# A change to a kernel

A Trainium2 kernel in Tile for eight cores. Each change is traced through the code before it is run; then its result is given, and at the end why.

## The inputs

From the reference program:

~~~python
D_MODEL = 2048
BATCH = 1
SEQ = 256
DEPTH = 2
N_A = DEPTH // 2
N_B = DEPTH - N_A
DIFF_HEADS = 16
DIFF_HEAD_DIM = D_MODEL // DIFF_HEADS // 2
DIFF_V_DIM = 2 * DIFF_HEAD_DIM
SB_HEADS = 16
SB_HEAD_DIM = D_MODEL // SB_HEADS
D_FF = -(-8 * D_MODEL // (3 * 256)) * 256
N_BUCKETS = 32
MAX_DISTANCE = 128
Q_BLOCK = 128
RMS_EPS = 1e-5
kernel_name = "yoco_diff_stickbreaking_trunk"
_drawn_inputs = setup_float32
def setup_float32(seed: int = 0) -> dict:
    key = jax.random.key(0)
    ks = jax.random.split(key, 20)
    D, F = D_MODEL, D_FF
    f32 = jnp.float32
    def w(k, shape, fan_in):
        return jax.random.normal(k, shape, f32) * (fan_in ** -0.5)
    def gain(k, shape):
        return 1.0 + 0.02 * jax.random.normal(k, shape, f32)
    return {
        "x": jax.random.normal(ks[0], (BATCH, SEQ, D), f32),
        "rel_bias": 0.5 * jax.random.normal(ks[1], (N_BUCKETS, DIFF_HEADS), f32),
        "attn_norm_g": gain(ks[2], (DEPTH, D)),
        "ffn_norm_g": gain(ks[3], (DEPTH, D)),
        "diff_w_qkv": w(ks[4], (N_A, D, 3 * D), D),
        "diff_w_o": w(ks[5], (N_A, D, D), D),
        "diff_lambda_q1": 0.1 * jax.random.normal(ks[6], (N_A, DIFF_HEAD_DIM), f32),
        "diff_lambda_k1": 0.1 * jax.random.normal(ks[7], (N_A, DIFF_HEAD_DIM), f32),
        "diff_lambda_q2": 0.1 * jax.random.normal(ks[8], (N_A, DIFF_HEAD_DIM), f32),
        "diff_lambda_k2": 0.1 * jax.random.normal(ks[9], (N_A, DIFF_HEAD_DIM), f32),
        "diff_subln_g": gain(ks[10], (N_A, DIFF_V_DIM)),
        "kv_norm_g": gain(ks[11], (D,)),
        "sb_w_kv": w(ks[12], (D, 2 * D), D),
        "sb_w_q": w(ks[13], (N_B, D, D), D),
        "sb_w_o": w(ks[14], (N_B, D, D), D),
        "ffn_w_gate": w(ks[15], (DEPTH, D, F), D),
        "ffn_w_up": w(ks[16], (DEPTH, D, F), D),
        "ffn_w_down": w(ks[17], (DEPTH, F, D), F),
        "final_norm_g": gain(ks[18], (D,)),
    }
def setup_float32(seed=0):
    import zlib
    import numpy as np
    out = dict(_drawn_inputs(seed))
    spreads = {}
    factors = {'ffn_norm_g': 3.427,
     'diff_lambda_q1': 2.866,
     'diff_lambda_k2': 8.0,
     'diff_subln_g': 3.328,
     'kv_norm_g': 18.65,
     'final_norm_g': 8.072}
    for name, (base, spread) in spreads.items():
        noise = np.random.default_rng([zlib.crc32(name.encode()), seed]).standard_normal(out[name].shape)
        drawn = base * np.exp(spread * noise) if base else spread * noise
        out[name] = __import__('jax').numpy.asarray(drawn.astype(out[name].dtype))
    for name, factor in factors.items():
        out[name] = (out[name] * factor).astype(out[name].dtype)
    return out
def setup_inputs():
    return {k: jnp.asarray(v).astype(jnp.bfloat16) for k, v in setup_float32(0).items()}
~~~

## The kernel

This version passes the check below.

~~~python
import math
import ml_dtypes
import numpy as np
import concourse.bass as bass
from concourse import mybir
AF = mybir.ActivationFunctionType
OP = mybir.AluOpType
AX = mybir.AxisListType
F32 = mybir.dt.float32
BF = mybir.dt.bfloat16
FH = mybir.dt.float16
ET = mybir.EngineType
MESH = ("core_a", "core_b", "hbm")
GROUPS = [list(range(8))]
EPS = 1e-5
SC = 2.0 ** -5
BIG = -1.0e30
N_BUCKETS = 32
MAX_DISTANCE = 128
def input_shard_spec():
    col3 = (None, None, MESH)
    return {
        "rel_bias": (None, MESH),
        "ffn_norm_g": (None, MESH),
        "final_norm_g": (MESH,),
        "diff_w_o": col3,
        "sb_w_q": col3,
        "sb_w_o": col3,
        "ffn_w_gate": col3,
        "ffn_w_up": col3,
    }
def _bucket(n):
    max_exact = N_BUCKETS // 2
    n = np.maximum(n, 0)
    nf = np.maximum(n, 1).astype(np.float32)
    large = max_exact + (
        np.log(nf / np.float32(max_exact)).astype(np.float32)
        / np.float32(math.log(MAX_DISTANCE / max_exact))
        * np.float32(N_BUCKETS - max_exact)
    ).astype(np.int32)
    large = np.minimum(large, N_BUCKETS - 1)
    return np.where(n < max_exact, n, large)
def _bias_table():
    rel = 255 - np.arange(384)
    tab = np.zeros((33, 384), np.float32)
    b = _bucket(rel)
    for i in range(384):
        if rel[i] >= 0:
            tab[b[i], i] = 1.0
        else:
            tab[32, i] = BIG
    return tab
def kernel(tc, ins, outs):
    nc = tc.nc
    x = ins["x"]
    out = outs[0]
    pid = nc.sync.partition_id()
    tabs = np.zeros((128, 3, 128), np.float32)
    tabs[:, 0, :] = np.eye(128)
    tabs[:, 1, :] = np.eye(128)[::-1]
    qi = np.arange(128)
    tabs[:, 2, :] = np.where(qi[None, :] < qi[:, None], 0.0, BIG)
    tabs_d = nc.inline_tensor(tabs.astype(ml_dtypes.bfloat16), name="tabs")
    bias_d = nc.inline_tensor(_bias_table().astype(ml_dtypes.bfloat16), name="bias_onehot")
    prev_dma = []
    window = [790000]
    def wload(dst, src):
        d = nc.sync.dma_start(out=dst, in_=src)
        ahead = 0
        for p, size in reversed(prev_dma):
            if ahead >= window[0]:
                tc.add_manual_dep(
                    d.ins,
                    p.ins.name,
                    mybir.DependencyInfo(mybir.DependencyClass.Sync, mybir.DependencyReason.DATA),
                    reason="bounded prefetch",
                )
                break
            ahead += size
        prev_dma.append((d, 2 * int(np.prod(dst.shape))))
        return d
    with (
        tc.tile_pool(name="const", bufs=1) as cp,
        tc.tile_pool(name="weights", bufs=1) as wp,
        tc.tile_pool(name="gather", bufs=1) as gp,
        tc.tile_pool(name="work", bufs=2) as kp,
        tc.tile_pool(name="dram", bufs=1, space=bass.MemoryType.DRAM) as dp,
        tc.tile_pool(name="psum", bufs=1, space=bass.MemoryType.PSUM) as pp,
        tc.manual_schedule(engines={ET.PE, ET.SP, ET.DVE, ET.Activation, ET.Pool}),
    ):
        og = [gp.tile([128, 8, 256], FH, name=f"og{t}") for t in range(2)]
        hg = [gp.tile([128, 8, 128], F32, name=f"hg{t}") for t in range(2)]
        stats = [gp.tile([128, 3, 8], F32, name=f"stats{t}") for t in range(2)]
        ag = [[gp.tile([128, 8, n, 128], FH, name=f"ag{i}{t}") for i, n in enumerate((2, 2, 2))] for t in range(2)]
        fg = [gp.tile([128, 8, 129], F32, name=f"fg{t}") for t in range(2)]
        parts = [ag[t][0][:].rearrange("p r n f -> p r (n f)") for t in range(2)]
        kvg = [fg[t][:, :, 0:128] for t in range(2)]
        early = wp.tile([128, 6, 2048], BF, name="early", tag="wd")
        xn = [early[:, t] for t in range(2)]
        xT = early[:, 2:4].rearrange("p a n -> p (a n)").bitcast(FH).rearrange("p (j n) -> p j n", j=16)
        junk = early[:, 4]
        shared = [b[:] for t in range(2) for b in (og[t], hg[t], stats[t], *ag[t], fg[t])]
        def load_xn(t):
            for hf in range(2):
                C = slice(hf * 1024, hf * 1024 + 1024)
                wload(xn[t][:, C], x[0, t * 128:(t + 1) * 128, C])
        tabs_b = cp.tile([128, 3, 128], BF, name="tabs_b")
        bias_b = cp.tile([33, 384], BF, name="bias_b")
        nc.scalar.dma_start(out=bias_b[:], in_=bias_d[:])
        load_xn(0)
        grow = cp.tile([32, 128], BF, name="grow")
        grow2 = cp.tile([64, 128], BF, name="grow2")
        rb = cp.tile([33, 2], BF, name="rb")
        warm = cp.tile([128, 128], BF, name="warm")
        nc.vector.memset(warm[:], 1.0)
        nc.vector.memset(rb[:], 1.0)
        nc.vector.memset(grow[:], 0.0)
        nc.gpsimd.memset(grow2[:], 0.0)
        ag_ = ins["attn_norm_g"]
        fg_ = ins["ffn_norm_g"]
        nc.scalar.dma_start(out=rb[0:32, :], in_=ins["rel_bias"][:, :])
        nc.scalar.dma_start(out=tabs_b[:], in_=tabs_d[:])
        nc.scalar.dma_start(out=grow[0:16, :], in_=ag_[0].rearrange("(a b) -> a b", b=128))
        w_qkv = ins["diff_w_qkv"][0].rearrange("(j p) n -> p j n", p=128)
        wqkv0 = [wp.tile([128, 16, 256], BF, name=f"wqkv0_{i}") for i in range(3)]
        def load_cols(w, src, off, n):
            st = 16 // n
            for q in range(n):
                js = slice(q * st, (q + 1) * st)
                wload(w[:, js, :], src[:, js, off])
        def load_qkv(i):
            load_cols(wqkv0[i], w_qkv, bass.ds(pid * 256 + 2048 * i, 256), 2)
        xs = cp.tile([128, 2, 256], BF, name="xs")
        lamv = cp.tile([128, 4, 64], BF, name="lamv")
        gfin = cp.tile([128, 256], BF, name="gfin")
        load_qkv(1)
        load_qkv(0)
        load_qkv(2)
        load_xn(1)
        wload(xs[:], x[0].rearrange("(t p) n -> p t n", p=128)[:, :, bass.ds(pid * 256, 256)])
        for i, n in enumerate(("q1", "k1", "q2", "k2")):
            nc.gpsimd.dma_start(out=lamv[:, i, :], in_=ins[f"diff_lambda_{n}"][:, :].to_broadcast([128, 64]))
        def late_loads():
            rows = lambda ap: ap.rearrange("(a b) -> a b", b=128)
            nc.gpsimd.dma_start(out=grow2[0:2, :], in_=rows(fg_[0]))
            nc.gpsimd.dma_start(out=grow2[2:4, :], in_=rows(fg_[1]))
            nc.gpsimd.dma_start(out=grow2[4:5, :], in_=ins["diff_subln_g"][:, :])
            nc.gpsimd.dma_start(out=grow2[5:21, :], in_=rows(ins["kv_norm_g"][:]))
            nc.gpsimd.dma_start(out=grow2[21:37, :], in_=rows(ag_[1]))
            nc.gpsimd.dma_start(
                out=gfin[:], in_=ins["final_norm_g"][:].rearrange("(a b) -> a b", a=1).to_broadcast([128, 256])
            )
        full = slice(0, 256)
        def load_o(src, name, tag):
            w = wp.tile([128, 16, 256], BF, name=name, tag=tag)
            load_cols(w, src[0].rearrange("(j p) n -> p j n", p=128), full, 4)
            return w
        wg1 = wp.tile([128, 16, 768], BF, name="wg1")
        wg2 = wp.tile([128, 16, 640], BF, name="wg2")
        def load_gu(layer):
            g = ins["ffn_w_gate"][layer].rearrange("(j p) n -> p j n", p=128)
            u = ins["ffn_w_up"][layer].rearrange("(j p) n -> p j n", p=128)
            for w, d0, src, lo, hi, n in (
                (wg2, 0, u, 0, 256, 4),
                (wg1, 0, g, 0, 320, 4),
                (wg2, 256, g, 320, 704, 8),
                (wg1, 320, u, 256, 704, 8),
            ):
                load_cols(w[:, :, d0:d0 + hi - lo], src, slice(lo, hi), n)
        def load_down0():
            d = ins["ffn_w_down"][0]
            for lo, hi, i in ((0, 256, 0), (320, 448, 2), (448, 704, 3)):
                n = (hi - lo) // 128
                for k in range(n):
                    wload(wdl[:, i + k, :], d[bass.ds(pid * 704 + lo + 128 * k, 128), :])
            wload(wdl[0:64, 5, :], d[bass.ds(pid * 704 + 256, 64), :])
        def load_down1():
            d = ins["ffn_w_down"][1].rearrange("(r f) n -> r f n", r=8)
            mine = bass.ds(pid * 256, 256)
            for r in range(8):
                wload(wd[:, r, 0:2], d[r, 0:256, mine].rearrange("(i p) n -> p i n", p=128))
                wload(wd[:, r, 2:5], d[r, 320:704, mine].rearrange("(i p) n -> p i n", p=128))
            dx = ins["ffn_w_down"][1].rearrange("(s e f) n -> e f s n", e=2, f=704)
            for e in range(2):
                wload(wdx[e * 64:(e + 1) * 64], dx[e, 256:320, :, mine])
        wo0 = load_o(ins["diff_w_o"], "wo0", "wo0")
        load_gu(0)
        def load_l1():
            w_kv = ins["sb_w_kv"][:, :].rearrange("(j p) n -> p j n", p=128)
            wk1 = wp.tile([128, 16, 256], BF, name="wk1", tag="wqkv0_1")
            wv1 = wp.tile([128, 16, 256], BF, name="wv1", tag="wqkv0_2")
            load_cols(wk1, w_kv, bass.ds(pid * 256, 256), 4)
            wq1 = load_o(ins["sb_w_q"], "wq1", "wqkv0_0")
            load_cols(wv1, w_kv, bass.ds(pid * 256 + 2048, 256), 4)
            return wk1, wv1, wq1
        identb, flipb, maskb = tabs_b[:, 0, :], tabs_b[:, 1, :], tabs_b[:, 2, :]
        identf_t = cp.tile([128, 128], F32, name="identf")
        identf = identf_t[:]
        idsc = cp.tile([128, 128], F32, name="idsc")
        identh_t = cp.tile([128, 128], FH, name="identh")
        identh = identh_t[:]
        onesb = cp.tile([128, 1], BF, name="onesb")
        nc.vector.memset(onesb[:], 1.0)
        mhalf = cp.tile([128, 4], F32, name="mhalf")
        nc.vector.memset(mhalf[:], -0.5)
        zer = cp.tile([128, 256], F32, name="zer")
        nc.gpsimd.memset(zer[:], 0.0)
        hv, sq, rgs = [None, None], [None, None], [None, None]
        qz = cp.tile([128, 2, 2, 2, 128], FH, name="qz")
        nc.vector.memset(qz[:], 0.0)
        actl = [cp.tile([128, 6, 128], FH, name=f"actl{t}") for t in range(2)]
        asx = [cp.tile([128, 2, 128], FH, name=f"asx{t}") for t in range(2)]
        for t in range(2):
            nc.gpsimd.memset(asx[t][:], 0.0)
            nc.gpsimd.memset(actl[t][64:128, 5, :], 0.0)
        kT = cp.tile([128, 2, 256], FH, name="kT")
        vN = [cp.tile([128, 256], FH, name=f"vN{t}") for t in range(2)]
        kT1 = cp.tile([128, 2, 256], FH, name="kT1")
        qT1 = cp.tile([128, 2, 256], FH, name="qT1")
        vN1 = [cp.tile([128, 256], FH, name=f"vN1{t}") for t in range(2)]
        gcol = cp.tile([128, 64], F32, name="gcol")
        hank = cp.tile([128, 2, 256], BF, name="hank")
        nlam = cp.tile([128, 1], F32, name="nlam")
        def mmt():
            return pp.tile([128, 512], F32, name="mm", tag="mm", bufs=3)
        def tpt(dt, n):
            return pp.tile([128, n], dt, name="tp", tag="tp", bufs=2)
        def sct():
            return pp.tile([128, 512], F32, name="sc", tag="sc", bufs=2)
        def avt():
            return av_bank[:, 0:256]
        av_bank = pp.tile([128, 512], F32, name="av_bank")
        wmp = av_bank[:, 256:384]
        def setup_small():
            ps = tpt(BF, 32)
            nc.tensor.transpose(ps[:], grow[:], identb[0:32, 0:32])
            nc.vector.tensor_scalar_mul(gcol[:, 0:16], ps[:, 0:16], SC)
        def setup_g2():
            ps = tpt(BF, 64)
            nc.tensor.transpose(ps[:], grow2[:], identb[0:64, 0:64])
            nc.scalar.activation(gcol[:, 16:20], ps[:, 0:4], AF.Copy, scale=SC)
            nc.scalar.activation(gcol[:, 20:21], ps[:, 4:5], AF.Copy, scale=0.8)
            nc.scalar.copy(gcol[:, 21:53], ps[:, 5:37])
        def setup_bias():
            ps = mmt()
            nc.tensor.matmul(ps[0:2, 0:384], lhsT=rb[:], rhs=bias_b[:], start=True, stop=True)
            cb = cp.tile([2, 384], BF, name="cb")
            nc.vector.tensor_copy(cb[:], ps[0:2, 0:384])
            for m in range(2):
                row = cb[m:m + 1, 0:256]
                src = bass.AP(tensor=row.tensor, offset=row.offset, ap=[list(row.ap[0]), [1, 128], [1, 256]])
                nc.gpsimd.dma_start(out=hank[:, m, :], in_=src)
        def warmup(n):
            for _ in range(n):
                nc.tensor.matmul(wmp, lhsT=warm[:], rhs=warm[:], start=True, stop=True)
        def setup_lam():
            lp = cp.tile([128, 2, 64], F32, name="lp")
            nc.gpsimd.tensor_tensor(lp[:, 0, :], lamv[:, 0, :], lamv[:, 1, :], op=OP.mult)
            nc.gpsimd.tensor_tensor(lp[:, 1, :], lamv[:, 2, :], lamv[:, 3, :], op=OP.mult)
            ls = cp.tile([128, 2], F32, name="ls")
            for i in range(2):
                nc.scalar.activation(lp[:, i, :], lp[:, i, :], AF.Copy, accum_out=ls[:, i:i + 1])
            le = cp.tile([128, 2], F32, name="le")
            nc.scalar.activation(le[:], ls[:], AF.Exp)
            lam_init = 0.8 - 0.6 * math.exp(-0.3 * 0)
            nc.gpsimd.tensor_tensor(nlam[:], le[:, 1:2], le[:, 0:1], op=OP.subtract)
            nc.gpsimd.tensor_scalar(nlam[:], nlam[:], -lam_init, None, op0=OP.add)
        def rsqrt(ss, eps, name, n=1):
            r = kp.tile([128, n], F32, name=f"r{name}", tag=f"r{name}")
            if eps is not None:
                nc.gpsimd.tensor_scalar(ss, ss, eps, None, op0=OP.add)
            nc.gpsimd.tensor_tensor(r[:], ss, mhalf[:, 0:n], op=OP.pow)
            return r
        def bcast(r, name):
            ps = tpt(F32, 128)
            nc.tensor.matmul(ps[:], lhsT=r[:, 0:1].to_broadcast([128, 128]), rhs=identf, start=True, stop=True)
            rbc = kp.tile([128, 128], F32, name=f"rbc{name}", tag="rbc", bufs=4)
            nc.scalar.copy(rbc[:], ps[:])
            return rbc
        def bc2(ap, n):
            return ap.unsqueeze(1).to_broadcast([ap.shape[0], n, ap.shape[1]])
        def pair(ap):
            return ap.rearrange("p (a b) -> p a b", a=2)
        class Link:
            def __init__(self, cc):
                self.cc, self.n = cc, 0
            def send(self, dst, src, pat="R p f -> S p R f"):
                sem = self.cc.sems[self.n]
                self.n += 1
                inc = self.cc.remote_dma_broadcast_einops(dst, src, remote_sem=sem, repeat=pat)
                self.cc.wait_inc(sem, inc, acquire=[dst])
            def exchange(self, dst, src):
                sem = self.cc.sems[self.n]
                self.n += 1
                inc = self.cc.remote_dma_broadcast_einops(dst, src, remote_sem=sem, rearrange="R p S f -> S p R f")
                self.cc.wait_inc(sem, inc, acquire=[dst])
        link = [None]
        def send(*a):
            link[0].send(*a)
        def proj_T(w, rhs_of, ps, n=1, mid=None):
            st = 16 // n
            for q in range(n):
                for m in range(2):
                    for j in range(q * st, (q + 1) * st):
                        nc.tensor.matmul(
                            ps[:, m * 128:(m + 1) * 128],
                            lhsT=w[:, j, m * 128:(m + 1) * 128],
                            rhs=rhs_of(j),
                            start=j == 0 and m == 0,
                            stop=j == 15 and m == 1,
                        )
                    if mid and m == 0 and q == n - 1:
                        mid()
        def proj_N(w, lhs_of, ps, mid=None):
            for j in range(16):
                if mid and j == 8:
                    mid()
                nc.tensor.matmul(ps[:, 0:256], lhsT=lhs_of(j), rhs=w[:, j, :], start=j == 0, stop=j == 15)
        rx, rxb = [None, None], [None, None]
        def xpose(t, groups, on_act=()):
            T = slice(t * 128, (t + 1) * 128)
            for q in groups:
                ps = tpt(BF, 512)
                for i in range(4):
                    j = q * 4 + i
                    nc.tensor.transpose(ps[:, i * 128:(i + 1) * 128], xn[t][:, j * 128:(j + 1) * 128], identb)
                if q in on_act:
                    for i in range(4):
                        j = q * 4 + i
                        nc.scalar.activation(
                            xT[:, j, T], ps[:, i * 128:(i + 1) * 128], AF.Copy, scale=gcol[:, j:j + 1]
                        )
                else:
                    nc.vector.tensor_tensor(
                        xT[:, q * 4:q * 4 + 4, T],
                        ps[:].rearrange("p (a b) -> p a b", a=4),
                        gcol[:, q * 4:q * 4 + 4].unsqueeze(2).to_broadcast([128, 4, 128]),
                        op=OP.mult,
                    )
                if t == 0 and q < 3:
                    warmup(2)
        def xstat(t):
            ss = kp.tile([128, 2], F32, name="ssx")
            sc = 2048.0 ** -0.5 / 32.0
            nc.scalar.activation(junk[:, 0:1024], xn[t][:, 0:1024], AF.Square, scale=sc, accum_out=ss[:, 0:1])
            if t == 0:
                nc.scalar.activation(junk[:, 1024:], xn[t][:, 1024:], AF.Square, scale=sc, accum_out=ss[:, 1:2])
            else:
                nc.vector.tensor_tensor_reduce(
                    junk[:, 1024:2048], xn[t][:, 1024:2048], xn[t][:, 1024:2048], sc * sc, 0.0,
                    OP.mult, OP.add, ss[:, 1:2],
                )
            s1 = kp.tile([128, 1], F32, name="ssx1")
            nc.gpsimd.tensor_scalar(s1[:], ss[:, 0:1], ss[:, 1:2], EPS / 1024.0, op0=OP.add, op1=OP.add)
            rx[t] = rsqrt(s1[:], None, f"x{t}")
        def resid():
            for t in range(2):
                ps = tpt(BF, 256)
                for c in range(2):
                    nc.tensor.transpose(ps[:, c * 128:(c + 1) * 128], xs[:, t, c * 128:(c + 1) * 128], identb)
                hv[t] = kp.tile([128, 2, 128], F32, name=f"hTx{t}", tag=f"hT{t}", bufs=2)
                nc.scalar.copy(hv[t][:], pair(ps[:]))
        def gained(t, g0):
            rg = kp.tile([128, 2, 128], F32, name=f"rg{t}", tag=f"rg{t}", bufs=1)
            for c in range(2):
                nc.scalar.activation(rg[:, c, :], hv[t][:, c, :], AF.Copy, scale=gcol[:, g0 + c:g0 + c + 1])
            rgs[t] = rg
        kq = {}
        def k0_mm(t, mid=None):
            kq["k"] = mmt()
            proj_T(wqkv0[1], lambda j: xT[:, j, t * 128:(t + 1) * 128], kq["k"], 2 - t, mid)
        def k0_out(t):
            rxb[t] = bcast(rx[t], f"x{t}")
            nc.vector.tensor_tensor(
                kT[:, :, t * 128:(t + 1) * 128], pair(kq["k"][:, 0:256]), bc2(rxb[t][:], 2), op=OP.mult
            )
        def q0_mm(t, mid=None):
            kq["q"] = mmt()
            proj_T(wqkv0[0], lambda j: xT[:, j, t * 128:(t + 1) * 128], kq["q"], 2 - t, mid)
        def q0_out(t):
            ps = kq["q"]
            for s in range(2):
                P = slice(64 * s, 64 * s + 64)
                nc.vector.scalar_tensor_tensor(
                    qz[P, t, :, s, :], pair(ps[P, 0:256]), 0.125, bc2(rxb[t][P, :], 2), op0=OP.mult, op1=OP.mult
                )
        def v0(t):
            ps = mmt()
            proj_N(wqkv0[2], lambda j: xT[:, j, t * 128:(t + 1) * 128], ps)
            nc.scalar.activation(vN[t][:], ps[:, 0:256], AF.Copy, scale=rx[t][:])
        a_sb = [[None, None], [None, None]]
        pend = {}
        def scores0_a(t):
            n = 128 * (t + 1)
            vs, es = [], []
            for m in range(2):
                ps = sct()
                v = ps[:].rearrange("p (s k) -> p s k", s=2)[:, :, 0:n]
                vs.append(v)
                for s in range(2):
                    nc.tensor.matmul(v[:, s, :], lhsT=flipb, rhs=hank[:, m, 256 - n:256], start=True, stop=False)
                    nc.tensor.matmul(v[:, s, :], lhsT=qz[:, t, m, s, :], rhs=kT[:, m, 0:n], start=False, stop=True)
                nmx = kp.tile([128, 2], F32, name="nmx")
                nc.vector.reduce_max(nmx[:], v, axis=AX.X, negate=True)
                e = kp.tile([128, 2, 256], F32, name="esm")
                sm = kp.tile([128, 2], F32, name="sm")
                for s in range(2):
                    nc.scalar.activation(
                        e[:, s, 0:n], v[:, s, :], AF.Exp, bias=nmx[:, s:s + 1], accum_out=sm[:, s:s + 1]
                    )
                es.append((e, sm))
            pend["s", t] = es
        def scores0_b(t):
            n = 128 * (t + 1)
            es = kp.tile([128, 2], F32, name="eps_s")
            for m in range(2):
                e, sm = pend["s", t][m]
                rs = kp.tile([128, 2], F32, name="rs")
                nc.vector.reciprocal(rs[:, 0:1], sm[:, 1:2])
                nc.vector.scalar_tensor_tensor(
                    rs[:, 1:2], rs[:, 0:1], sm[:, 0:1], nlam[:], op0=OP.mult, op1=OP.mult
                )
                a = kp.tile([128, 256], FH, name="a_sb", tag="a_sb", bufs=4)
                nc.vector.scalar_tensor_tensor(
                    a[:, 0:n], e[:, 1, 0:n], rs[:, 1:2], e[:, 0, 0:n], op0=OP.mult, op1=OP.add
                )
                nc.gpsimd.tensor_scalar(
                    es[:, m:m + 1], sm[:, 0:1], sm[:, 0:1], EPS, op0=OP.mult, op1=OP.mult
                )
                a_sb[t][m] = a
            pend["e", t] = es
        def transpose_a(t, m):
            aT = kp.tile([128, 2, 128], FH, name="aT", tag="aT", bufs=3)
            ps = tpt(FH, 256)
            for kb in range(t + 1):
                nc.tensor.transpose(
                    ps[:, kb * 128:(kb + 1) * 128], a_sb[t][m][:, kb * 128:(kb + 1) * 128], identh
                )
            nc.scalar.copy(aT[:, 0:t + 1, :], ps[:, 0:128 * (t + 1)].rearrange("p (a b) -> p a b", b=128))
            return aT
        def av0_t(t, fill=0):
            aTs = pend["aT", t] = []
            for m in range(2):
                aTs.append(transpose_a(t, m))
                warmup(fill)
        def av0_m(t):
            aTs = pend["aT", t]
            ps = avt()
            ss = kp.tile([128, 2], F32, name="sso")
            junk = kp.tile([128, 2, 128], BF, name="junko")
            for m in range(2):
                M = slice(m * 128, (m + 1) * 128)
                for kb in range(t + 1):
                    nc.tensor.matmul(
                        ps[:, M], lhsT=aTs[m][:, kb, :], rhs=vN[kb][:, M], start=kb == 0, stop=kb == t
                    )
                nc.scalar.activation(junk[:, m, :], ps[:, M], AF.Square, scale=128.0 ** -0.5, accum_out=ss[:, m:m + 1])
            nc.gpsimd.tensor_tensor(ss[:], ss[:], pend["e", t][:], op=OP.add)
            pend["o", t] = (ps, rsqrt(ss[:], None, f"o{t}", n=2))
        def av0_b(t):
            ps, r = pend["o", t]
            on = kp.tile([128, 256], FH, name="on")
            pt = tpt(FH, 256)
            for m in range(2):
                M = slice(m * 128, (m + 1) * 128)
                nc.vector.tensor_scalar_mul(on[:, M], ps[:, M], r[:, m:m + 1])
                nc.tensor.transpose(pt[:, M], on[:, M], identh)
            osend = kp.tile([128, 256], FH, name="osend", tag="osend")
            nc.scalar.activation(osend[:], pt[:], AF.Copy, scale=gcol[:, 20:21])
            send(og[t][:], osend[:])
        def square_h(hT):
            sq = kp.tile([128, 2, 128], BF, name="sq")
            nc.scalar.activation(sq[:], hT[:], AF.Square, scale=2048.0 ** -0.5 / 32.0)
            return sq
        def send_stat(t, i, sq):
            st = tpt(F32, 4)
            for c in range(2):
                nc.tensor.matmul(st[:, 0:1], lhsT=sq[:, c, :], rhs=onesb[:], start=c == 0, stop=c == 1)
            sm = kp.tile([128, 1], F32, name="stat", tag="stat", bufs=3)
            nc.scalar.copy(sm[:], st[:, 0:1])
            send(stats[t][:, i, :], sm[:], "R p o -> S p (R o)")
        def recv_r(hs, name):
            ss = kp.tile([128, 1], F32, name="ssr")
            j8 = kp.tile([128, 8], F32, name="j8")
            nc.scalar.activation(j8[:], hs, AF.Copy, bias=EPS / 8192.0, accum_out=ss[:])
            return rsqrt(ss[:], None, name)
        def hcol(g, j):
            return g[:, j // 2, (j % 2) * 64:(j % 2) * 64 + 64].bitcast(FH)
        def new_msg(t):
            m = kp.tile([128, 128], F32, name=f"msg{t}", tag=f"msg{t}")
            return m, m[:].bitcast(FH)
        def oproj(t, w, g0, name, mid=None):
            ps = mmt()
            proj_T(w, lambda j: og[t][:, j // 2, (j % 2) * 128:(j % 2) * 128 + 128], ps, 1, mid)
            mw, msg = new_msg(t)
            for c in range(2):
                C = slice(c * 128, (c + 1) * 128)
                nc.vector.scalar_tensor_tensor(
                    msg[:, C], ps[:, C], gcol[:, g0 + c:g0 + c + 1], rgs[t][:, c, :], op0=OP.mult, op1=OP.add
                )
            send(hg[t][:], mw[:])
            hT = kp.tile([128, 2, 128], F32, name=f"hT{name}", tag=f"hT{t}", bufs=2)
            nc.vector.tensor_tensor(hT[:], pair(ps[:, 0:256]), hv[t][:], op=OP.add)
            hv[t] = hT
            sq[t] = square_h(hT)
        def ffn_in(t, si, pb, st, hooks={}):
            ps = mmt()
            if pb == 0:
                slots = [wg1[:, :, 0:128], wg1[:, :, 128:256], wg2[:, :, 0:128], wg2[:, :, 128:256]]
            elif pb == 1:
                slots = [wg2[:, :, 256:384], wg1[:, :, 384:512], wg1[:, :, 256:384]]
            else:
                slots = [wg2[:, :, 384:512], wg2[:, :, 512:640], wg1[:, :, 512:640], wg1[:, :, 640:768]]
            for i, sl in enumerate(slots):
                for j in range(16):
                    nc.tensor.matmul(
                        ps[:, i * 128:(i + 1) * 128], lhsT=sl[:, j], rhs=hcol(hg[t], j), start=j == 0, stop=j == 15
                    )
                if i in hooks:
                    hooks[i]()
                if pb == 0 and i == 3:
                    st["rbc"] = bcast(recv_r(stats[t][:, si, :], f"f{t}"), f"f{t}")
            rbc = st["rbc"]
            p3 = ps[:].rearrange("p (s b) -> p s b", b=128)
            def swiglu(items):
                v = []
                for g, u, dst, P, n, tg in items:
                    z = kp.tile([128, 2, 128], F32, name="z" + tg, tag="za")
                    th = kp.tile([128, 2, 128], F32, name="th" + tg, tag="tha")
                    uu = kp.tile([128, 2, 128], F32, name="uu" + tg, tag="uua")
                    v.append((z[0:P, 0:n, :], th[0:P, 0:n, :], uu[0:P, 0:n, :]))
                    nc.vector.tensor_tensor(v[-1][0], g, bc2(rbc[0:P, :], n), op=OP.mult)
                    nc.scalar.activation(v[-1][1], v[-1][0], AF.Tanh, scale=0.5)
                for (g, u, dst, P, n, tg), (zz, tt, uv) in zip(items, v):
                    ub = rbc[0:P, :] if P == 128 else rbc[64:128, :]
                    nc.vector.scalar_tensor_tensor(uv, u, 0.5 * SC, bc2(ub, n), op0=OP.mult, op1=OP.mult)
                for (g, u, dst, P, n, tg), (zz, tt, uv) in zip(items, v):
                    nc.vector.scalar_tensor_tensor(zz, tt, 1.0, zz, op0=OP.add, op1=OP.mult)
                for (g, u, dst, P, n, tg), (zz, tt, uv) in zip(items, v):
                    nc.vector.tensor_tensor(dst, zz, uv, op=OP.mult)
            pat = "R p i f -> S p R i f"
            if si == 0:
                a = actl[t]
                if pb != 1:
                    i = 0 if pb == 0 else 3
                    swiglu([(p3[:, 0:2, :], p3[:, 2:4, :], a[:, i:i + 2, :], 128, 2, "a")])
                else:
                    swiglu([
                        (p3[:, 0:1, :], p3[:, 1:2, :], a[:, 2:3, :], 128, 1, "b"),
                        (p3[0:64, 2:3, :], p3[64:128, 2:3, :], a[0:64, 5:6, :], 64, 1, "c"),
                    ])
            elif pb != 1:
                asend = kp.tile([128, 2, 128], FH, name="asend", tag="asend", bufs=2)
                swiglu([(p3[:, 0:2, :], p3[:, 2:4, :], asend[:], 128, 2, "a")])
                send(ag[t][pb][:], asend[:], pat)
            else:
                asend = asx[t]
                swiglu([
                    (p3[:, 0:1, :], p3[:, 1:2, :], asend[:, 0:1, :], 128, 1, "b"),
                    (p3[0:64, 2:3, :], p3[64:128, 2:3, :], asend[0:64, 1:2, :], 64, 1, "c"),
                ])
                send(ag[t][1][:], asend[:], pat)
        def tail_shift(t):
            v = ag[t][1][:, :, 1, :].rearrange("p (s e) f -> p s e f", e=2)
            nc.vector.tensor_copy(v[64:128, :, 0, :], v[0:64, :, 1, :])
        def act_tiles(t):
            for pb, lst in ((0, (0, 1)), (1, (2,)), (2, (3, 4))):
                for r in range(8):
                    for n, i in enumerate(lst):
                        yield ag[t][pb][:, r, n, :], wd[:, r, i, :]
                if pb == 1:
                    for s in range(4):
                        yield ag[t][1][:, 2 * s, 1, :], wdx[:, s, :]
        def scaled(t):
            hs = kp.tile([128, 256], F32, name=f"hs{t}", tag=f"rg{t}", bufs=1)
            nc.scalar.activation(hs[:], hv[t][:].rearrange("p a b -> p (a b)"), AF.Copy, scale=SC)
            rgs[t] = hs
        def down_rows(t, hook=None):
            part = og[t]
            flat = part[:].rearrange("p s f -> p (s f)")
            for h in range(2):
                if h and hook:
                    hook()
                pss = [mmt(), mmt()]
                for ki, ks in enumerate(((0, 1, 2, 5), (3, 4))):
                    for b in range(2):
                        for q in range(4):
                            f = 8 * h + 4 * b + q
                            for i in ks:
                                nc.tensor.matmul(
                                    pss[b][:, q * 128:(q + 1) * 128],
                                    lhsT=wdl[:, i, f * 128:(f + 1) * 128],
                                    rhs=actl[t][:, i, :],
                                    start=q == 0 and i == 0,
                                    stop=q == 3 and i == 4,
                                )
                        if ki:
                            B = slice((2 * h + b) * 512, (2 * h + b + 1) * 512)
                            if b:
                                nc.vector.tensor_copy(flat[:, B], pss[b][:])
                            else:
                                nc.scalar.copy(flat[:, B], pss[b][:])
            link[0].exchange(parts[t], part[:])
        def reduce_h(t, name):
            p = parts[t]
            s1 = kp.tile([128, 4, 256], FH, name="red1", bufs=1)
            nc.vector.tensor_tensor(s1[:], p[:, 0:4, :], p[:, 4:8, :], op=OP.add)
            s2 = kp.tile([128, 2, 256], FH, name="red2", bufs=1)
            nc.vector.tensor_tensor(s2[:], s1[:, 0:2, :], s1[:, 2:4, :], op=OP.add)
            s3 = kp.tile([128, 256], F32, name="red3", bufs=1)
            nc.vector.tensor_tensor(s3[:], s2[:, 0, :], s2[:, 1, :], op=OP.add)
            mw, msg = new_msg(t)
            nc.vector.tensor_tensor(msg, s3[:], rgs[t][:], op=OP.add)
            send(kvg[t], mw[:])
            return lambda: reduced(t, name, s3)
        def reduced(t, name, s3):
            h2 = kp.tile([128, 2, 128], F32, name=f"hT{name}", tag=f"hT{t}", bufs=2)
            nc.vector.scalar_tensor_tensor(h2[:], pair(s3[:]), 1.0 / SC, hv[t][:], op0=OP.mult, op1=OP.add)
            hv[t] = h2
            sq[t] = square_h(h2)
        def gain_w(w, g0, js):
            for j in js:
                if j % 3 != 2:
                    nc.vector.tensor_scalar_mul(w[:, j, :].bitcast(FH), w[:, j, :], gcol[:, g0 + j:g0 + j + 1])
                else:
                    nc.scalar.activation(
                        w[:, j, :].bitcast(FH), w[:, j, :], AF.Copy, scale=gcol[:, g0 + j:g0 + j + 1]
                    )
        st1 = [{}, {}]
        def k1_mm(t, mid=None):
            st1[t]["k"] = mmt()
            proj_T(wk1.bitcast(FH), lambda j: hcol(kvg[t], j), st1[t]["k"], 1, mid)
        def q1_mm(t, mid=None):
            st1[t]["q"] = mmt()
            proj_T(wq1.bitcast(FH), lambda j: hcol(kvg[t], j), st1[t]["q"], 1, mid)
        def kq1_r(t):
            st1[t]["r"] = recv_r(stats[t][:, 1, :], f"a{t}")
        def kq1_bc(t):
            st1[t]["rbc"] = bcast(st1[t]["r"], f"a{t}")
        def k1_out(t):
            T = slice(t * 128, (t + 1) * 128)
            rbc = st1[t]["rbc"]
            nc.vector.tensor_tensor(kT1[:, :, T], pair(st1[t]["k"][:, 0:256]), bc2(rbc[:], 2), op=OP.mult)
        def q1_out(t):
            T = slice(t * 128, (t + 1) * 128)
            rbc = st1[t]["rbc"]
            nc.vector.scalar_tensor_tensor(
                qT1[:, :, T], pair(st1[t]["q"][:, 0:256]), 128 ** -0.5, bc2(rbc[:], 2), op0=OP.mult, op1=OP.mult
            )
        def v1(t, mid=None):
            ps = mmt()
            proj_N(wv1.bitcast(FH), lambda j: hcol(kvg[t], j), ps, mid)
            nc.scalar.activation(vN1[t][:], ps[:, 0:256], AF.Copy, scale=st1[t]["r"][:])
        def scores1(t):
            n = 128 * (t + 1)
            oms = []
            for m in range(2):
                ps = sct()
                nc.tensor.matmul(
                    ps[:, 0:n], lhsT=qT1[:, m, t * 128:(t + 1) * 128], rhs=kT1[:, m, 0:n], start=True, stop=False
                )
                nc.tensor.matmul(ps[:, n - 128:n], lhsT=identb, rhs=maskb, start=False, stop=True)
                om = kp.tile([128, 256], F32, name="om", tag="esm")
                nc.scalar.activation(om[:, 0:n], ps[:, 0:n], AF.Sigmoid, scale=-1.0)
                oms.append(om)
            for m in range(2):
                om = oms[m]
                cum = kp.tile([128, 257], F32, name="cum")
                nc.gpsimd.memset(cum[:, n:n + 1], 1.0)
                nc.vector.tensor_tensor_scan(
                    cum[:, 0:n][:, ::-1], om[:, 0:n][:, ::-1], zer[:, 0:n], 1.0, op0=OP.mult, op1=OP.add
                )
                a = kp.tile([128, 256], FH, name="a_sb", tag="a_sb", bufs=4)
                nc.vector.tensor_tensor(a[:, 0:n], cum[:, 1:n + 1], cum[:, 0:n], op=OP.subtract)
                a_sb[t][m] = a
        def av1_t(t):
            pend["aT1", t] = [transpose_a(t, m) for m in range(2)]
        def av1_m(t):
            aTs = pend["aT1", t]
            ps = avt()
            for m in range(2):
                M = slice(m * 128, (m + 1) * 128)
                for kb in range(t + 1):
                    nc.tensor.matmul(
                        ps[:, M], lhsT=vN1[kb][:, M], rhs=aTs[m][:, kb, :], start=kb == 0, stop=kb == t
                    )
            osend = kp.tile([128, 256], FH, name="osend", tag="osend")
            nc.scalar.copy(osend[:], ps[:])
            send(og[t][:], osend[:])
        def down_final(t):
            ps = mmt()
            for c in range(2):
                nc.tensor.matmul(
                    ps[:, c * 128:(c + 1) * 128], lhsT=hv[t][:, c, :], rhs=idsc[:], start=c == 0, stop=False
                )
            for k, (a, ww) in enumerate(act_tiles(t)):
                nc.tensor.matmul(ps[:, 0:256], lhsT=a, rhs=ww, start=False, stop=k == 43)
            msg_w = kp.tile([128, 129], F32, name="msgf", tag="msgf")
            msg = msg_w[:].bitcast(FH)
            junk = kp.tile([128, 256], BF, name="junkf", tag="tha")
            nc.scalar.activation(
                junk[:], ps[:, 0:256], AF.Square, scale=2048.0 ** -0.5 / 32.0 / SC, accum_out=msg_w[:, 128:129]
            )
            nc.vector.tensor_tensor(msg[:, 0:256], ps[:, 0:256], gfin[:], op=OP.mult)
            send(fg[t][:], msg_w[:])
        def finish(t):
            r = recv_r(fg[t][:, :, 128:129].rearrange("p r o -> p (r o)"), f"z{t}")
            of = og[t][:].bitcast(BF)
            for i in range(2):
                R = slice(4 * i, 4 * i + 4)
                nc.vector.tensor_scalar_mul(of[:, R, :], fg[t][:, R, 0:128].bitcast(FH), r[:])
                nc.sync.dma_start(
                    out=out[0, t * 128:(t + 1) * 128, i * 1024:(i + 1) * 1024].rearrange("p (r f) -> p r f", r=4),
                    in_=of[:, R, :],
                )
        with tc.collective(replica_groups=GROUPS, shared_outs=shared, sems=26) as cc:
            link[0] = Link(cc)
            warmup(34)
            setup_bias()
            nc.gpsimd.tensor_copy(identf, identb)
            nc.gpsimd.tensor_copy(identh, identb)
            setup_small()
            warmup(4)
            xstat(0)
            xpose(0, range(4))
            setup_lam()
            k0_mm(0)
            k0_out(0)
            late_loads()
            nc.gpsimd.tensor_scalar(idsc[:], identb, SC, None, op0=OP.mult)
            q0_mm(0)
            q0_out(0)
            scores0_a(0)
            scores0_b(0)
            v0(0)
            setup_g2()
            xpose(1, (0, 1))
            warmup(6)
            av0_t(0, 4)
            av0_m(0)
            xpose(1, (2, 3), (3,))
            k0_mm(1, lambda: av0_b(0))
            xstat(1)
            q0_mm(1)
            k0_out(1)
            q0_out(1)
            resid()
            gained(0, 16)
            warmup(4)
            oproj(0, wo0, 16, "a1")
            scores0_a(1)
            v0(1)
            scores0_b(1)
            wdl = wp.tile([128, 6, 2048], BF, name="wdl", tag="wd")
            load_down0()
            window[0] = 400000
            wk1, wv1, wq1 = load_l1()
            send_stat(0, 0, sq[0])
            gained(1, 16)
            st = [{}, {}]
            ffn_in(0, 0, 0, st[0], {0: lambda: av0_t(1), 2: lambda: av0_m(1)})
            nc.gpsimd.memset(wdl[64:128, 5, :], 0.0)
            ffn_in(0, 0, 1, st[0], {1: lambda: av0_b(1)})
            ffn_in(0, 0, 2, st[0])
            oproj(1, wo0, 16, "b1")
            wo1 = load_o(ins["sb_w_o"], "wo1", "wo0")
            scaled(0)
            scaled(1)
            down_rows(0, lambda: send_stat(1, 0, sq[1]))
            gain_w(wk1, 21, range(0, 16))
            ffn_in(1, 0, 0, st[1])
            reduce_h(0, "a2")()
            gain_w(wq1, 37, range(0, 16))
            ffn_in(1, 0, 1, st[1])
            gain_w(wv1, 21, range(0, 16))
            ffn_in(1, 0, 2, st[1], {0: lambda: send_stat(0, 1, sq[0])})
            load_gu(1)
            gained(0, 18)
            nc.scalar.activation(mhalf[:, 2:3], mhalf[:, 0:1], AF.Sigmoid)
            down_rows(1, lambda: (kq1_r(0), kq1_bc(0)))
            wd = wp.tile([128, 8, 5, 256], BF, name="wd", tag="wd")
            wdx = wp.tile([128, 4, 256], BF, name="wdx")
            load_down1()
            k1_mm(0)
            k1_out(0)
            q1_mm(0)
            more = reduce_h(1, "b2")
            q1_out(0)
            more()
            v1(0, lambda: scores1(0))
            send_stat(1, 1, sq[1])
            k1_mm(1, lambda: av1_t(0))
            kq1_r(1)
            av1_m(0)
            gained(1, 18)
            q1_mm(1)
            kq1_bc(1)
            k1_out(1)
            q1_out(1)
            v1(1, lambda: oproj(0, wo1, 18, "a3"))
            scores1(1)
            st = [{}, {}]
            ffn_in(0, 2, 0, st[0], {0: lambda: (av1_t(1), send_stat(0, 2, sq[0])), 1: lambda: av1_m(1)})
            ffn_in(0, 2, 1, st[0], {2: lambda: oproj(1, wo1, 18, "b3")})
            send_stat(1, 2, sq[1])
            ffn_in(0, 2, 2, st[0])
            ffn_in(1, 2, 0, st[1])
            ffn_in(1, 2, 1, st[1])
            tail_shift(0)
            ffn_in(1, 2, 2, st[1])
            down_final(0)
            tail_shift(1)
            down_final(1)
            finish(0)
            finish(1)
~~~

## The check

Each version is built for the chip and then run in the instruction-level simulator with its race detector on. The run must end, and the outputs must be finite and agree with the reference within bounds. A version can fail by a data race, a semaphore race, a deadlock, NaN or inf, wrong values, a read of memory that it has not written, or a refusal by the build. The simulator fills memory that was never written with NaN and refuses most reads of bytes that still belong to an earlier tile. Tile gives a tile its slot at its first write; tiles of one tag take their slots in the order in which the code first writes them, while other ready work may be reordered; a deadlock over slots is found when the kernel is built.

## Change 1, to the kernel above

~~~diff
--- before.py
+++ after.py
@@ -174,7 +174,8 @@
                 for k in range(n):
                     wload(wdl[:, i + k, :], d[bass.ds(pid * 704 + lo + 128 * k, 128), :])
             wload(wdl[0:64, 5, :], d[bass.ds(pid * 704 + 256, 64), :])
-        def load_down1():
+        def load_down1(after):
+            prev_dma.append((after, window[0]))
             d = ins["ffn_w_down"][1].rearrange("(r f) n -> r f n", r=8)
             mine = bass.ds(pid * 256, 256)
             for r in range(8):
@@ -503,7 +504,8 @@
             nc.vector.tensor_tensor(hT[:], pair(ps[:, 0:256]), hv[t][:], op=OP.add)
             hv[t] = hT
             sq[t] = square_h(hT)
-        def ffn_in(t, si, pb, st, hooks={}):
+        last_mm = [None]
+        def ffn_in(t, si, pb, st, hooks={}, defer=False):
             ps = mmt()
             if pb == 0:
                 slots = [wg1[:, :, 0:128], wg1[:, :, 128:256], wg2[:, :, 0:128], wg2[:, :, 128:256]]
@@ -513,13 +515,19 @@
                 slots = [wg2[:, :, 384:512], wg2[:, :, 512:640], wg1[:, :, 512:640], wg1[:, :, 640:768]]
             for i, sl in enumerate(slots):
                 for j in range(16):
-                    nc.tensor.matmul(
+                    last_mm[0] = nc.tensor.matmul(
                         ps[:, i * 128:(i + 1) * 128], lhsT=sl[:, j], rhs=hcol(hg[t], j), start=j == 0, stop=j == 15
                     )
                 if i in hooks:
                     hooks[i]()
-                if pb == 0 and i == 3:
-                    st["rbc"] = bcast(recv_r(stats[t][:, si, :], f"f{t}"), f"f{t}")
+                if pb == 0 and i == 3 and not defer:
+                    ffn_r(t, si, st)
+            if defer:
+                return lambda: (ffn_r(t, si, st), ffn_act(t, si, pb, st, ps))
+            ffn_act(t, si, pb, st, ps)
+        def ffn_r(t, si, st):
+            st["rbc"] = bcast(recv_r(stats[t][:, si, :], f"f{t}"), f"f{t}")
+        def ffn_act(t, si, pb, st, ps):
             rbc = st["rbc"]
             p3 = ps[:].rearrange("p (s b) -> p s b", b=128)
             def swiglu(items):
@@ -758,9 +766,9 @@
             send_stat(0, 0, sq[0])
             gained(1, 16)
             st = [{}, {}]
-            ffn_in(0, 0, 0, st[0], {0: lambda: av0_t(1), 2: lambda: av0_m(1)})
+            post = ffn_in(0, 0, 0, st[0], {0: lambda: av0_t(1), 2: lambda: av0_m(1)}, True)
             nc.gpsimd.memset(wdl[64:128, 5, :], 0.0)
-            ffn_in(0, 0, 1, st[0], {1: lambda: av0_b(1)})
+            ffn_in(0, 0, 1, st[0], {0: post, 1: lambda: av0_b(1)})
             ffn_in(0, 0, 2, st[0])
             oproj(1, wo0, 16, "b1")
             wo1 = load_o(ins["sb_w_o"], "wo1", "wo0")
@@ -771,39 +779,42 @@
             ffn_in(1, 0, 0, st[1])
             reduce_h(0, "a2")()
             gain_w(wq1, 37, range(0, 16))
-            ffn_in(1, 0, 1, st[1])
-            gain_w(wv1, 21, range(0, 16))
-            ffn_in(1, 0, 2, st[1], {0: lambda: send_stat(0, 1, sq[0])})
+            ffn_in(1, 0, 1, st[1], {2: lambda: send_stat(0, 1, sq[0])})
+            ffn_in(1, 0, 2, st[1])
             load_gu(1)
             gained(0, 18)
             nc.scalar.activation(mhalf[:, 2:3], mhalf[:, 0:1], AF.Sigmoid)
+            gain_w(wv1, 21, range(0, 12))
             down_rows(1, lambda: (kq1_r(0), kq1_bc(0)))
-            wd = wp.tile([128, 8, 5, 256], BF, name="wd", tag="wd")
-            wdx = wp.tile([128, 4, 256], BF, name="wdx")
-            load_down1()
+            gain_w(wv1, 21, range(12, 16))
             k1_mm(0)
             k1_out(0)
             q1_mm(0)
+            q1_out(0)
             more = reduce_h(1, "b2")
-            q1_out(0)
+            v1(0, lambda: scores1(0))
             more()
-            v1(0, lambda: scores1(0))
-            send_stat(1, 1, sq[1])
-            k1_mm(1, lambda: av1_t(0))
+            warmup(8)
+            av1_t(0)
             kq1_r(1)
             av1_m(0)
+            send_stat(1, 1, sq[1])
             gained(1, 18)
-            q1_mm(1)
+            k1_mm(1)
+            oproj(0, wo1, 18, "a3")
             kq1_bc(1)
             k1_out(1)
+            q1_mm(1)
             q1_out(1)
-            v1(1, lambda: oproj(0, wo1, 18, "a3"))
+            v1(1)
             scores1(1)
             st = [{}, {}]
-            ffn_in(0, 2, 0, st[0], {0: lambda: (av1_t(1), send_stat(0, 2, sq[0])), 1: lambda: av1_m(1)})
+            ffn_in(0, 2, 0, st[0], {0: lambda: (send_stat(0, 2, sq[0]), av1_t(1)), 1: lambda: av1_m(1)})
+            wd = wp.tile([128, 8, 5, 256], BF, name="wd", tag="wd")
+            wdx = wp.tile([128, 4, 256], BF, name="wdx")
+            load_down1(last_mm[0])
             ffn_in(0, 2, 1, st[0], {2: lambda: oproj(1, wo1, 18, "b3")})
-            send_stat(1, 2, sq[1])
-            ffn_in(0, 2, 2, st[0])
+            ffn_in(0, 2, 2, st[0], {2: lambda: send_stat(1, 2, sq[1])})
             ffn_in(1, 2, 0, st[1])
             ffn_in(1, 2, 1, st[1])
             tail_shift(0)
~~~

### Trace

1. Diff, in order.
- `load_down1(after)`: pushes `(after, window[0])` onto `prev_dma`.
- `last_mm`, `defer`: `ffn_in` records its matmul handle. `ffn_r` and `ffn_act` are split out, so PSUM tag `mm` (3 buffers) may be held longer.
- `ffn_in(0,0,0)` is deferred, and `post` runs as hook 0 of `ffn_in(0,0,1)`.
- `send_stat(0,1)` moves to hook 2 of `ffn_in(1,0,1)`; `gain_w(wv1)` is split 0..11 and 12..15 around `down_rows(1)`.
- `wd`, `wdx` and `load_down1` move after `ffn_in(0,2,0)`.
- `q1_out(0)` now precedes `reduce_h(1)`, and `v1(0)` precedes `more()`.
- `warmup(8)` (`av_bank` columns 256:384) and `av1_t(0)` come next; `send_stat(1,1)` moves after `kq1_r(1)` and `av1_m(0)`.
- `k1_mm(1)`, `oproj(0, a3)`, `q1_mm(1)` and `v1(1)` are reordered.
- `send_stat(0,2)` precedes `av1_t(1)`; `send_stat(1,2)` becomes a hook.

2. Does the prefetch bound still form legal dependences? `window[0]` is 400000 when `load_down1` runs. Trip r=0, first load: reversed `prev_dma` begins with `after`, `ahead` becomes 400000, and the dependence goes to the DMA before it. The loads weigh 131072 and 196608 bytes. At r=1, second load, `ahead` is 131072+196608+131072 = 458752 on reaching `after`, so that load depends on the recorded matmul. That matmul was issued already and needs no `wd`, so no cycle. Early `wd` loads still need the `wdl` readers, which end in `down_rows(1)`, earlier in code. `wd` is first read in `down_final(0)`, later. This place closes.

3. Does the deferral starve `mm` or lose `rbc`? `ffn_in(0,0,0)` holds one `mm` buffer and `ffn_in(0,0,1)` takes a second; its hook after slot 0 runs `post`, which calls `ffn_r` (tag `tp`) and `ffn_act`, releasing the first. `st["rbc"]` is set inside `post`, before pb=1 reaches `rbc = st["rbc"]` in `ffn_act`. `stats[0][:, 0, :]` was sent by `send_stat(0, 0, sq[0])` before. Hook 1's `av0_b(1)` uses `av_bank`, filled by `av0_m(1)`. Two live buffers of three: closed.

4. `gain_w(wv1)`: indices 0..11 and 12..15 cover all sixteen once; first reader `v1(0)` follows both. Each j reads and writes the same 2-byte elements in place, as before. Closed.

5. `send_stat(0,1)` runs in hook 2 of `ffn_in(1,0,1)`. `sq[0]` came from `reduce_h(0, "a2")()` above it. Reader `kq1_r(0)` is in the hook of `down_rows(1)`, later. Closed by code order and by `acquire=[dst]`.

6. `q1_out(0)` reads `st1[0]["rbc"]`, set by `kq1_bc(0)` in `down_rows(1)`. `st1[0]["q"]` comes from `q1_mm(0)`. `v1(0)` reads `kvg[0]`, `wv1` and `st1[0]["r"]`, all made earlier. Its hook `scores1(0)` needs `kT1` and `qT1` columns 0:128, written by `k1_out(0)` and `q1_out(0)`. `more()` writes `hv[1]` and `sq[1]` from `s3`, whose single `red3` buffer is not overwritten in between. Closed.

7. `warmup(8)` writes `av_bank[:, 256:384]` with `start=True`. The Trainium skill's PSUM page says a first matmul clears the written bits of the whole 2 KiB bank on its quadrants. Does that cut an open group in columns 0:256? `av1_m(0)` comes after, opening its own group, and `av0_m(1)` finished long before. Nothing is open. Closed.

8. `stats[1]`, next in order. The printed sequence is now:
`more()`, `warmup(8)`, `av1_t(0)`, `kq1_r(1)`, `av1_m(0)`, `send_stat(1, 1, sq[1])`.
`kq1_r(1)` is `recv_r(stats[t][:, 1, :], f"a{t}")` with t=1, so ScalarE reads `stats[1][:, 1, :]`, eight fp32 per partition. Who writes those 32 bytes first? The writers of `stats[1]` are `send_stat(1, 0, ...)` (index 0), `send_stat(1, 1, ...)` (index 1) and `send_stat(1, 2, ...)` (index 2). No memset touches `stats`; it is a one-buffer tile of `gather` without a shared tag. Before the change `send_stat(1, 1, sq[1])` stood ahead of `kq1_r(1)`; now it stands after.

9. Could the write arrive anyway, from other cores? All cores run the same code. A fast core might land its own column in a slower core's tile before the read, but a core's own column comes from its own `send_stat`, whose `nc.scalar.copy(sm[:], st[:, 0:1])` is on ScalarE behind the `nc.scalar.activation(j8[:], hs, ...)` of `kq1_r(1)`. The schedule is manual for that engine, and the PSUM page calls the ScalarE queue strict FIFO. The own column is therefore unwritten at the read on every schedule. Dependency tracking cannot rescue it, because a read coming earlier in the code makes the later send wait for it, not the reverse.

10. Consequence: the read takes never-written bytes, filled with NaN by the simulator. The accumulated `ss` becomes NaN, as do `r`, `rbc`, `kT1`, `qT1` and `vN1[1]`. Another consequence is that a peer's broadcast into index 1 of this core's tile is not visibly ordered against this core's read, since the peer needs only the earlier exchange. That overlap is possible, while the unwritten read is certain and comes before it.

11. Remaining places. `oproj(0, a3)` between `k1_mm(1)` and `k1_out(1)`: `mm` holds `k` and the `oproj` buffer, two of three; `q1_mm(1)` follows `k1_out(1)`. `og[0]` was sent in `av1_m(0)`. `rgs[0]` is `gained(0, 18)`. `sq` has two buffers: `send_stat(1,1)` reads b2 before b3 is written, and `send_stat(0,2)` reads a3 after it is made. `send_stat(1,2)` in hook 2 of `ffn_in(0,2,2)` follows b3 and precedes its reader in `ffn_in(1,2,0)`. The number of sends is unchanged, so 26 semaphores still match. These close.

12. Weighing: the certain fault is the read of `stats[1][:, 1, :]` by `kq1_r(1)` before `send_stat(1, 1, sq[1])`. It should appear as a read of memory never written; the NaN it spreads into the outputs is the same fault seen later, and the remote overlap is a weaker possibility. The forecast is a failure at that read.

Verdict before the run: it reads memory that it has not written, or goes out of bounds (chance of passing: 4 in 100).

### Result

The version read memory that it had not written, or went out of bounds.

~~~text
concourse.bass_interp.WorkerFailure: Worker process crashed during simulation: 1 (exit code 1), 5 (exit code 1), 6 (exit code 1), 7 (exit code 1), 8 (exit code 1)
Worker 1 raised RuntimeError: Attempt to read data for sbuf tensor stats1_120 (id: 11) accessed memory that's uninitialized
(The other workers' errors are in this exception's `raised`, and on stderr.)
~~~

## Trying a fix

Step 8 found this fault: the message's `stats1_120` is `stats[1]`, and the uninitialized bytes are index 1, read by `kq1_r(1)` ahead of `send_stat(1, 1, sq[1])`. Worker 1 is one core. The read belongs after the send, which keeps its new place behind `av1_m(0)`.

~~~diff
--- before.py
+++ after.py
@@ -797,7 +797,7 @@
             warmup(8)
             av1_t(0)
-            kq1_r(1)
             av1_m(0)
             send_stat(1, 1, sq[1])
+            kq1_r(1)
             gained(1, 18)
             k1_mm(1)
~~~

The declared arrival of all eight columns now precedes the read in the code, so `kq1_r(1)` waits for the count. Its result is first needed by `kq1_bc(1)`, still later. No send, semaphore or tile is added, and no core waits for a peer's later send. The remaining risk is a second fault hidden behind the crash, in the moved `wd` loads or the reordered `oproj(0, wo1, 18, "a3")`; recounting shows none. Chance of passing: 88 in 100.

The patched version passed the check.

The run confirms that the uninitialized read is gone, and the check reports no second fault; the patched version was not run on a chip. The patch cures the fault by placing the read behind the declared wait. It gives up only the place of `kq1_r(1)` ahead of `av1_m(0)`: ScalarE now waits for the peers' columns just before `gained(1, 18)`, and after `gained(1, 18)` would also have served.

## Why change 1 failed

The deciding rule is a settled fact of the tools: `wait_inc`, as called here, executes nothing and makes this core's later accesses to the `acquire=[dst]` buffers wait for the count, not its earlier ones. Before the change the send stood ahead of `k1_mm(1)` and the receive, which protected the read. A chip would be harmed (not run): ScalarE would sum stale SBUF bytes into the norm factor of token block 1.

The trace in hindsight. Steps 8 and 9 decided it. The recounts of step 2 (458752 bytes), step 8 (32 bytes) and step 11 (26 sends) hold.

False: step 10, "The accumulated `ss` becomes NaN, as do `r`, `rbc`, `kT1`, `qT1`": the simulator stopped at the read, so nothing spread, and only columns 128:256 of `kT1` and `qT1` depend on this `r`. Step 12, "the NaN it spreads into the outputs", falls likewise.

The result settles that the read is refused. The peer write that step 10 calls not visibly ordered was not reported, so the run neither shows nor excludes it; in the patched version the read follows the send's `acquire`, and so waits for that write.

To carry over. When a change reorders calls around a broadcast, check for each receive that was moved, or that a moved send has passed, that the send declaring the wait on that same index is written before it, since `wait_inc` does not hold earlier accesses to that buffer.
